# A change to a kernel

A Trainium2 kernel in raw Bass. Each change is traced through the code before it is run; then its result is given, and at the end why.

## The inputs

From the reference program:

~~~python
D_MODEL = 1024
BATCH = 1
SEQ = 512
DEPTH = 1
PLE_DIM = 256
D_RG = D_MODEL // 2
RG_BLOCKS = 8
RG_BLOCK = D_RG // RG_BLOCKS
CONV_WIDTH = 4
RG_C = 8.0
D_HG = D_MODEL // 2
HG_HEAD_DIM = 128
HG_HEADS = D_HG // HG_HEAD_DIM
HG_CHUNK = 64
D_MIX = D_RG + D_HG
D_IN = 2 * D_RG + 4 * D_HG
EPS = 1e-6
DEPTH_2 = 4
CTX_LEN = 256
GRID_W = 64
N_MIXERS = 3
N_CONV_LAYERS = (DEPTH_2 + 2) // N_MIXERS
N_RWKV_LAYERS = (DEPTH_2 + 1) // N_MIXERS
N_ATTN_LAYERS = DEPTH_2 // N_MIXERS
CONV_WIDTH_2 = 31
RWKV_HEAD = 64
RWKV_HEADS = D_MODEL // RWKV_HEAD
DECAY_LORA = 64
ICLR_LORA = 64
ATTN_HEAD = 128
ATTN_Q_HEADS = D_MODEL // 64
ATTN_KV_HEADS = ATTN_Q_HEADS // 2
ATTN_GROUP = ATTN_Q_HEADS // ATTN_KV_HEADS
ATTN_QW = ATTN_Q_HEADS * ATTN_HEAD
ATTN_KVW = ATTN_KV_HEADS * ATTN_HEAD
Q_BLOCK = 128
ROPE_THETA = 10000.0
AXIS_DIM = ATTN_HEAD // 2
NORM_EPS = 1e-6
LN_EPS = 1e-5
GN_EPS = 64e-5
_drawn_inputs = setup_inputs
def setup_inputs(seed=0):
    out = dict(first_inputs(seed))
    for name, value in second_inputs(seed + 1).items():
        if name != "x":
            out[name + "_2"] = value
    return out
def setup_inputs(seed=0):
    import zlib
    import numpy as np
    out = dict(_drawn_inputs(seed))
    spreads = {}
    factors = {'conv_b': 2.735,
     'rg_ba': 8.0,
     'rg_bx': 6.442,
     'hg_lb': 8.0,
     'ple_norm_w': 2.824,
     'b_ple_gate': 2.79,
     'norm_g_2': 2.88,
     'conv_db_2': 4.808,
     'conv_ln_g_2': 5.447,
     'conv_ln_b_2': 6.332,
     'rwkv_w1_2': 8.0,
     'rwkv_w2_2': 8.0,
     'rwkv_a0_2': 3.354,
     'rwkv_a1_2': 2.955,
     'rwkv_a2_2': 2.873,
     'rwkv_ln_g_2': 8.0,
     'rwkv_ln_b_2': 8.0,
     'attn_q_g_2': 8.0,
     'attn_k_g_2': 8.0,
     'final_g_2': 2.864}
    for name, (base, spread) in spreads.items():
        noise = np.random.default_rng([zlib.crc32(name.encode()), seed]).standard_normal(out[name].shape)
        drawn = base * np.exp(spread * noise) if base else spread * noise
        out[name] = jnp.asarray(drawn.astype(out[name].dtype))
    for name, factor in factors.items():
        out[name] = (out[name] * factor).astype(out[name].dtype)
    return out
~~~

## The kernel

This version passes the check below. Parts that the changes do not touch are left out, as marked.

~~~python
from contextlib import ExitStack
import numpy as np
import concourse.bass as bass
from concourse import mybir
P = 128
D = 1024
DT = D // P
TX, TC = 512, 256
TT = TX + TC
CH = 64
NCX, NCC = TX // CH, TC // CH
NSTEP = NCX + NCC
# ... lines 13 to 64 left out
def rope_tables():
    row = np.repeat(np.arange(TX // 64), 64).astype(np.float32)
    col = (np.arange(TX) % 64).astype(np.float32)
    inv = (1.0 / (np.float32(10000.0) ** (np.arange(0, 64, 2, dtype=np.float32) / np.float32(64)))).astype(np.float32)
    ang = np.concatenate([inv[:, None] * row[None]] * 2 + [inv[:, None] * col[None]] * 2, 0).astype(np.float32)
    return np.concatenate([np.cos(ang), np.sin(ang)], 1).astype(np.float32)
def weight_plan():
    plan, start = [], {}
    def stage(name, body, mod=None):
        start[name] = len(plan)
        for n, b in enumerate(body):
            plan.append(b)
            if mod is not None and n < 24:
# ... lines 78 to 124 left out
class Chain:
    def __init__(self, sem):
        self.sem, self.n, self.base = sem, 0, 0
    def inc(self, ins):
        self.n += 1
        ins.then_inc(self.sem, 1)
    def wait(self, eng):
        eng.wait_ge(self.sem, self.base + self.n)
    def link(self, eng, ins):
        self.inc(ins)
        self.wait(eng)
def two_blocks(nc, xT, pT, ctxT, vectors, consts, rope, weights, outT, stop=None, dump=None):
# ... lines 137 to 145 left out
    with ctx:
# ... lines 147 to 171 left out
        def C(name, k=0, n=None):
            a = CT[name][0] + k
            return CON[:, a:a + (CT[name][1] if n is None else n)]
# ... lines 175 to 193 left out
        def vtt(o, a, b, op=ALU.mult):
            return nc.vector.tensor_tensor(o, a, b, op)
        def vts(o, a, s1, s2=None, op0=ALU.mult, op1=None):
            if s2 is None:
# ... lines 198 to 211 left out
        def mod_finish(layer):
            b = V("mod_b_2", 24 * layer, 24).rearrange("p (m o) -> p m o", o=1).broadcast_to([P, 24, 2])
            dlink(vtt(MODL[:, layer], PMOD, b, ALU.add))
        def mod_gain(layer):
            g = V("norm_g_2", 8 * layer, 8).rearrange("p (m o) -> p m o", o=1).broadcast_to([P, 8, 2])
            dlink(stt(GA, MODL[:, layer, 8:16], 1.0, g, ALU.add, ALU.mult))
# ... lines 218 to 298 left out
        with nc.Block() as block:
# ... lines 300 to 302 left out
            def _(v):
# ... lines 304 to 312 left out
                dlink(vts(t2, E_, 2.0, None, ALU.add))
# ... lines 314 to 316 left out
                dlink(vts(t1, t3, 1.0 / 19, 1.0 / 17, ALU.mult, ALU.add))
                for q in (15, 13, 11, 9, 7, 5, 3, 1):
                    dlink(vtt(t1, t1, t3))
                    dlink(vts(t1, t1, 1.0 / q, None, ALU.add))
                dlink(stt(t1, t1, 2.0, t2, ALU.mult, ALU.mult))
                dlink(vts(t0, t0, 0.0, None, ALU.max))
                dlink(vtt(t1, t1, t0, ALU.add))
# ... lines 324 to 326 left out
                dlink(vtt(t2, a0, a1, ALU.add))
# ... lines 328 to 389 left out
        with nc.Block() as block:
# ... lines 391 to 394 left out
            def _(v):
                mod_finish(0)
                for m in range(4):
                    dlink(vts(XC[:, m, :], XAP[:, m, 3:3 + TX], V("conv_w", 12 + m), V("conv_b", m), ALU.mult, ALU.add))
                    for j in range(3):
                        ins = stt(XC[:, m, :], XAP[:, m, j:j + TX], V("conv_w", 4 * j + m), XC[:, m, :], ALU.mult, ALU.add)
# ... lines 401 to 428 left out
        with nc.Block() as block:
# ... lines 430 to 438 left out
            def _(v):
                for m in range(4):
                    v.wait_ge(tanh_ready, m + 1)
                    dlink(vtt(RG[:, m, :], AG[:, m, :], AG[:, m, :]))
                    stt(TH[:, m, :], RG[:, m, :], 1.0, TH[:, m, :], ALU.add, ALU.mult).then_inc(root_asked, 1)
                    dlink(vtt(IG[:, m, :], IG[:, m, :], XC[:, m, :]))
                for m in range(4):
# ... lines 446 to 448 left out
                    dlink(nc.vector.tensor_tensor_scan(XC[:, m, :], AG[:, m, :], IG[:, m, :], 0.0, ALU.mult, ALU.add))
# ... lines 450 to 466 left out
        with nc.Block() as block:
            @block.vector
            def _(v):
                for m in range(4):
                    dlink(nc.vector.tensor_tensor_scan(BC[:, m, :], CMASK, SF[:, m, :], 0.0, ALU.mult, ALU.add))
# ... lines 472 to 521 left out
        with nc.Block() as block:
# ... lines 523 to 542 left out
            def _(v):
                for h in range(4):
                    dlink(nc.vector.memset(ST[:, h, 0, :], 0.0))
                    v.wait_ge(ds_done, 2 * h + 2)
                    for n in range(NCX - 1):
                        o = 2048 + (n % 2) * 512 + (n // 2) * P
                        ins = stt(ST[:, h, n + 1, :], ST[:, h, n, :], EB[:, h, n * CH + CH - 1:n * CH + CH], PS[:, o:o + P], ALU.mult, ALU.add)
# ... lines 550 to 579 left out
        def add_products(stage, rhs, width, gate):
            freed = sem("freed")
            halves = [(0, TX, 0), (TX, TT, 1)][:1 if width == TX else 2]
            with nc.Block() as block:
# ... lines 584 to 593 left out
                def _(v):
                    for m in range(DT):
                        v.wait_ge(blocks_done, START[stage] + m + 1)
                        for a, b, c in halves:
                            p = PS[:, (m % 2) * 1024 + a:(m % 2) * 1024 + b]
                            if gate is None:
                                vtt(X[:, m, a:b], p, X[:, m, a:b], ALU.add).then_inc(freed, 1)
                            else:
                                stt(X[:, m, a:b], p, gate(m, c), X[:, m, a:b], ALU.mult, ALU.add).then_inc(freed, 1)
# ... lines 603 to 624 left out
        with nc.Block() as block:
# ... lines 626 to 651 left out
            def _(v):
                for m in range(DT):
# ... lines 654 to 657 left out
                    dlink(vtt(X[:, m, 0:TX], X[:, m, 0:TX], GT[:, m, :], ALU.add))
# ... lines 659 to 667 left out
        def conv_layer(layer, j_, width, next_mod):
# ... lines 669 to 682 left out
            step = 2 if next_mod is not None else 1
            nh = len(halves)
            with nc.Block() as block:
# ... lines 686 to 689 left out
                def _(pe):
                    for m in range(DT):
                        for part, read in enumerate((a_read, b_read, g_read)):
# ... lines 693 to 695 left out
                            if next_mod is not None:
# ... lines 697 to 718 left out
                def _(v):
                    for m in range(DT):
                        v.wait_ge(s_free, nh * (m + 1))
                        pieces = [(0, TX, yoff[0]), (TX, TT, yoff[1])] if nh == 2 else [(0, TX // 2, yoff[0]), (TX // 2, TX, yoff[0] + TX // 2)]
                        for t in range(TAPS):
                            for n, (a, b, y) in enumerate(pieces):
                                src = YP[:, m, y + t - PAD:y + t - PAD + b - a]
                                wt = V("conv_dw_2", (j_ * TAPS + t) * DT + m)
                                if t == 0:
                                    ins = vts(Z[:, m, a:b], src, wt, V("conv_db_2", j_ * DT + m), ALU.mult, ALU.add)
                                else:
                                    if n == 0:
                                        dve_chain.wait(v)
                                    ins = stt(Z[:, m, a:b], src, wt, Z[:, m, a:b], ALU.mult, ALU.add)
                                dve_chain.inc(ins)
                        dve_chain.wait(v)
            z_summed, centred = sem("z_summed"), sem("centred")
            with nc.Block() as block:
# ... lines 737 to 746 left out
                def _(v):
                    if next_mod is not None:
# ... lines 749 to 788 left out
        with nc.Block() as block:
            @block.vector
            def _(v):
                for z in (0, TX + 1, TX + 2, TX + TC + 3):
                    dlink(nc.vector.memset(HP[:, :, z:z + 1], 0.0))
                for a, b, c in HALF:
                    n, o = b - a, hoff[c]
                    dlink(vtt(XX[:, :, a:b], HP[:, :, o - 1:o - 1 + n], HP[:, :, o + 1:o + 1 + n], ALU.add))
# ... lines 797 to 808 left out
        with nc.Block() as block:
# ... lines 810 to 813 left out
            def _(v):
                for n, mu in enumerate(lerps):
                    if n >= 2:
                        v.wait_ge(l_used, n - 1)
                    for k in range(DT):
                        for a, b, c in HALF:
                            ins = stt(L2[:, n % 2, k, a:b], XX[:, k, a:b], V("rwkv_mu_2", mu * DT + k),
                                      HP[:, k, hoff[c]:hoff[c] + b - a], ALU.mult, ALU.add)
# ... lines 822 to 896 left out
        TINV = [take(NSTEP, P) for _ in range(2)]
        BKT = [take(NSTEP, 2, CH) for _ in range(2)]
        UV = [take(NSTEP, 2, CH) for _ in range(2)]
        AV = [take(NSTEP, CH) for _ in range(2)]
        AR = [take(NSTEP, 2, CH) for _ in range(2)]
        EBC = [take(NSTEP) for _ in range(2)]
        BK = take(NSTEP, 2, CH)
        VS = take(TT + 2 * CH)
        BON, BONV, GATE = take(TT), take(TT), take(TT)
        O2 = take(2, TT)
        KK, A_, B_, C_, D_, E_, F_ = (take(TT) for _ in range(7))
        OS = take(TT)
        ST = take(2, CH)
        RS = take(CH)
        PC = take(6)
        PCF = take(2)
        IN = X.rearrange("p k t -> p (k t)").rearrange("p (q t) -> p q t", q=8)
        GU = 3
        grp = [{n: take(GU, P) for n in ("AT", "PQ", "PT", "T1", "NT0", "NT1")} for _ in range(2)]
        CM = take(TT)
        NSUP = NSTEP // (2 * GU)
        NLV = 5
        loaded, y_out = sem("pair_loaded"), sem("y_out")
        m_sem = {n: sem(n) for n in ("dve_prep", "kk_ready", "kk_squared", "kk_summed", "kk_logged", "kk_root", "b_ready", "exp_ready",
                                     "a_laid", "a_turned", "dve_inv", "n_masked", "p_ready", "t_done", "t_copied", "up_done",
                                     "pt_added", "state_ready", "r_done", "r_added", "u_done", "u_low", "u_high",
                                     "s_done", "o_done", "o_copied")}
        q_sem = {n: sem(n) for n in ("dve_q", "ar_ready", "v_ready", "v_turned", "v_copied", "g_done", "g_masked", "bk_decayed",
                                     "av_done", "bk_turned", "bonus_done",
                                     "f_dve", "f_summed", "f_act", "bonus_read")}
        def chunk3(t):
            return t.rearrange("p (n t) -> p n t", t=CH)
        def bank(n, w=512):
            return PS[:, n * 512:n * 512 + w]
        HS = (slice(0, 64), slice(64, 128))
        def prep_vector(v, d, i):
            ch = Chain(m_sem["dve_prep"])
            if d == 0:
                v.wait_ge(loaded, i * 16 + 16)
                for q, n in enumerate(("rwkv_k_k_2", "rwkv_k_a_2", "rwkv_r_k_2", "rwkv_ln_g_2", "rwkv_ln_b_2")):
                    ch.link(v, nc.vector.tensor_copy(PC[:, q:q + 1], VEC[:, bass.ds(i + VT[n][0], 1)]))
                ch.link(v, vts(PC[:, 5:6], PC[:, 1:2], -1.0, 1.0, ALU.mult, ALU.add))
                vts(KK, IN[:, 1, :], PC[:, 0:1]).then_inc(m_sem["kk_ready"], 1)
                yield
            ch.link(v, vts(B_, IN[:, 4 + d, :], -float(np.exp(-0.5))))
            yield
            o = 1 if d == 0 else -1
            ch.link(v, nc.vector.tensor_tensor_scan(C_[:, ::o], CM, B_[:, ::o], 0.0, ALU.mult, ALU.add))
            yield
            vtt(B_, C_, B_, ALU.subtract).then_inc(m_sem["b_ready"], 1)
            yield
            ch.link(v, vts(A_, IN[:, 6 + d, :], PC[:, 1:2], PC[:, 5:6], ALU.mult, ALU.add))
            yield
            ch.link(v, vtt(A_, A_, IN[:, 1, :]))
            yield
            if d == 0:
                ch.link(v, nc.vector.tensor_copy(BON, A_))
            else:
                ch.link(v, vtt(BON, BON, A_, ALU.add))
                yield
                ch.link(v, stt(BON, IN[:, 0, :], PC[:, 2:3], BON, ALU.mult, ALU.mult))
            yield
            v.wait_ge(m_sem["exp_ready"], 3)
            for h in range(2):
                ch.link(v, vtt(BK[HS[h], :, 1 - h, :], chunk3(A_)[HS[h]], chunk3(E_)[HS[h]]))
                yield
            if d == 0:
                v.wait_ge(m_sem["kk_root"], 1)
                ch.link(v, vtt(KK, KK, OS))
                yield
            ch.link(v, vtt(A_, KK, IN[:, 6 + d, :]))
            yield
            for h in range(2):
                ch.inc(vtt(BK[HS[h], :, h, :], chunk3(A_)[HS[h]], chunk3(E_)[HS[h]]))
                yield
        def prep_scalar(a, d):
            if d == 0:
                a.wait_ge(m_sem["kk_ready"], 1)
                act(F_, KK, ACT.Square).then_inc(m_sem["kk_squared"], 1)
                yield
                for n, (lo, hi) in enumerate(((0, 512), (512, TT))):
                    a.wait_ge(m_sem["kk_summed"], n + 1)
                    act(OS[:, lo:hi], bank(4 + n, hi - lo), ACT.Ln, bias=EPSC[1e-12]).then_inc(m_sem["kk_logged"], 1)
                    yield
                a.wait_ge(m_sem["kk_logged"], 2)
                act(OS, OS, ACT.Exp, scale=-0.5).then_inc(m_sem["kk_root"], 1)
                yield
            else:
                yield
                yield
                yield
            a.wait_ge(m_sem["b_ready"], 1)
            act(E_, C_, ACT.Exp, scale=-1.0).then_inc(m_sem["exp_ready"], 1)
            yield
            act(F_, B_, ACT.Exp).then_inc(m_sem["exp_ready"], 1)
            yield
            act(D_, C_, ACT.Exp).then_inc(m_sem["exp_ready"], 1)
            yield
        def prep_tensor(pe, d):
            if d == 0:
                pe.wait_ge(m_sem["kk_squared"], 1)
                mm(bank(4), C("ones64"), F_[:, 0:512]).then_inc(m_sem["kk_summed"], 1)
                mm(bank(5, TT - 512), C("ones64"), F_[:, 512:TT]).then_inc(m_sem["kk_summed"], 1)
                yield
        identb = C("ident").rearrange("p (o t) -> p o t", o=1).broadcast_to([P, GU, P])
        def maskb(level):
            return C("inv_mask", level * P, P).rearrange("p (o t) -> p o t", o=1).broadcast_to([P, GU, P])
        def bank3(n):
            return bank(n, GU * P).rearrange("p (q t) -> p q t", q=GU)
        INV_SLOTS = NSUP * (2 + 4 * NLV)
        def inv_tensor(pe, d, kk_beside):
            for s in range(NSUP):
                for e in range(2):
                    g, n = grp[e], 2 * s + e
                    pe.wait_ge(m_sem["a_laid"], n + 1)
                    for q in range(GU):
                        last = nc.tensor.transpose(bank(3 * e)[:, q * P:q * P + P], g["AT"][:, q, :], C("ident"))
                    last.then_inc(m_sem["a_turned"], 1)
                    yield
                for lv in range(NLV):
                    for e in range(2):
                        g, n = grp[e], (s * NLV + lv) * 2 + e
                        pe.wait_ge(m_sem["n_masked"], n + 1)
                        pe.wait_ge(m_sem["p_ready"], n + 1)
                        for q in range(GU):
                            last = mm(bank(3 * e)[:, q * P:q * P + P], g[f"NT{lv % 2}"][:, q, :], g["PQ"][:, q, :])
                        last.then_inc(m_sem["t_done"], 1)
                        yield
# ... lines 1025 to 1030 stand in the diff
                            last = mm(bank(3 * e + 1)[:, q * P:q * P + P], g["T1"][:, q, :], g["PT"][:, q, :])
                        if lv < NLV - 1:
                            for q in range(GU):
                                last = mm(bank(3 * e + 2)[:, q * P:q * P + P], g["PT"][:, q, :], g["T1"][:, q, :])
                        last.then_inc(m_sem["up_done"], 1)
                        yield
        def inv_pool(gp):
            for s in range(NSUP):
                for lv in range(NLV):
                    for e in range(2):
                        g, n = grp[e], (s * NLV + lv) * 2 + e
                        if lv == 0:
                            gp.wait_ge(m_sem["a_laid"], 2 * s + e + 1)
                        if n >= 4:
                            gp.wait_ge(m_sem["t_done"], n - 3)
                        nc.gpsimd.tensor_tensor(g[f"NT{lv % 2}"], g["AT"], maskb(lv + 1), ALU.mult).then_inc(m_sem["n_masked"], 1)
        def inv_scalar(a):
            for s in range(NSUP):
                yield
                yield
                for lv in range(NLV):
                    for e in range(2):
                        n = (s * NLV + lv) * 2 + e
                        a.wait_ge(m_sem["t_done"], n + 1)
                        act(grp[e]["T1"], bank3(3 * e), ACT.Copy).then_inc(m_sem["t_copied"], 1)
                        yield
                    yield
                    yield
        def inv_vector(v, d):
            ch = Chain(m_sem["dve_inv"])
            for s in range(NSUP):
                for e in range(2):
                    g, n = grp[e], 2 * s + e
                    if s >= 1:
                        v.wait_ge(m_sem["n_masked"], s * 2 * NLV)
                    us = slice(GU * n, GU * n + GU)
                    ch.link(v, nc.vector.tensor_copy(g["AT"][0:64, :, 0:64], GM[d][0:64, us, 0, 0:64]))
                    nc.vector.tensor_copy(g["AT"][64:128, :, 64:128], GM[d][64:128, us, 1, 64:128]).then_inc(m_sem["a_laid"], 1)
                    v.wait_ge(m_sem["a_laid"], n + 1)
                    ch.link(v, vtt(g["PT"], g["AT"], maskb(0)))
                    ch.link(v, vtt(g["PT"], g["PT"], identb, ALU.add))
                    v.wait_ge(m_sem["a_turned"], n + 1)
                    ch.link(v, vtt(g["PQ"], bank3(3 * e), maskb(0)))
                    vtt(g["PQ"], g["PQ"], identb, ALU.add).then_inc(m_sem["p_ready"], 1)
                    yield
                for lv in range(NLV):
                    yield
                    yield
# ... lines 1079 to 1091 stand in the diff
        R_, U_, S_ = (PS[:, 6 * 512 + n * CH:6 * 512 + n * CH + CH] for n in range(3))
        O_ = PS[:, 7 * 512:7 * 512 + CH]
        CHAIN_SLOTS = 3 * NSTEP
        def chain_tensor(pe, d):
            for st in range(NSTEP):
                u = chunk_of(d, st)
                S = ST[:, st % 2, :]
                pe.wait_ge(m_sem["state_ready"], st + 1)
                for h in range(2):
                    last = mm(R_[HS[h]], AR[d][HS[h], u, 0, :], S[HS[h]])
                last.then_inc(m_sem["r_done"], 1)
                yield
                pe.wait_ge(m_sem["r_added"], st + 1)
                mm(U_, TINV[d][:, u, :], RS).then_inc(m_sem["u_done"], 1)
                yield
                pe.wait_ge(m_sem["u_low"], st + 1)
                pe.wait_ge(m_sem["u_high"], st + 1)
                for h in range(2):
                    last = mm(S_[HS[h]], BKT[d][:, u, h, :], UV[d][:, u, h, :])
                last.then_inc(m_sem["s_done"], 1)
                if st >= 1:
                    pe.wait_ge(m_sem["o_copied"], st)
                for h in range(2):
                    rc = slice(64, 128) if h == 0 else slice(0, 64)
                    mm(O_[HS[h]], UV[d][:, u, h, :], GM[d][:, u, h, rc], True, False)
                    last = mm(O_[HS[h]], S[HS[h]], AR[d][HS[h], u, 1, :], False, True)
                last.then_inc(m_sem["o_done"], 1)
                yield
        def chain_vector(v, d):
            nc.vector.memset(ST[:, 0, :], 0.0).then_inc(m_sem["state_ready"], 1)
            for st in range(NSTEP):
                u = chunk_of(d, st)
                v.wait_ge(m_sem["r_done"], st + 1)
                vtt(RS, R_, AV[d][:, u, :], ALU.add).then_inc(m_sem["r_added"], 1)
                yield
                v.wait_ge(m_sem["u_done"], st + 1)
                nc.vector.tensor_copy(UV[d][0:64, u, 0, :], U_[0:64]).then_inc(m_sem["u_low"], 1)
                yield
                v.wait_ge(m_sem["s_done"], st + 1)
                if st >= 1:
                    v.wait_ge(m_sem["o_done"], st)
                v.wait_ge(m_sem["state_ready"], st + 1)
                stt(ST[:, (st + 1) % 2, :], ST[:, st % 2, :], EBC[d][:, u:u + 1], S_, ALU.mult, ALU.add).then_inc(m_sem["state_ready"], 1)
                yield
        def chain_scalar(a, d):
            for st in range(NSTEP):
                u = chunk_of(d, st)
                yield
                a.wait_ge(m_sem["u_done"], st + 1)
                act(UV[d][64:128, u, 1, :], U_[64:128], ACT.Copy).then_inc(m_sem["u_high"], 1)
                yield
                a.wait_ge(m_sem["o_done"], st + 1)
                act(O2[:, d, u * CH:u * CH + CH], O_, ACT.Copy).then_inc(m_sem["o_copied"], 1)
                yield
        def advance(gen):
            return next(gen, None) if gen is not None else None
        def interleave(inv, chain, prep):
            done = 0
            for t in range(INV_SLOTS if inv is not None else CHAIN_SLOTS):
                advance(inv)
# ... lines 1152 to 1158 stand in the diff
                    pass
        def long_block(inv_d, chain_d, prep_d, i, load):
            with nc.Block() as block:
                @block.sync
                def _(sp):
                    if load is not None:
                        sp.wait_ge(y_out, load * 16)
                        sp.dma_start(IN, rwkv_dram[bass.ds(load, 1)].rearrange("a q p t -> p (a q) t")).then_inc(loaded, 16)
                @block.tensor
                def _(pe):
                    interleave(None if inv_d is None else inv_tensor(pe, inv_d, prep_d == 0), None if chain_d is None else chain_tensor(pe, chain_d),
                               None if prep_d is None else prep_tensor(pe, prep_d))
                @block.vector
                def _(v):
                    interleave(None if inv_d is None else inv_vector(v, inv_d), None if chain_d is None else chain_vector(v, chain_d),
                               None if prep_d is None else prep_vector(v, prep_d, i))
                @block.scalar
                def _(a):
                    interleave(None if inv_d is None else inv_scalar(a), None if chain_d is None else chain_scalar(a, chain_d),
                               None if prep_d is None else prep_scalar(a, prep_d))
                @block.gpsimd
                def _(gp):
                    for s in q_sem.values():
                        gp.sem_clear(s)
                    if inv_d is not None:
                        inv_pool(gp)
        def products_block(d):
            with nc.Block() as block:
                @block.vector
                def _(v):
                    ch = Chain(q_sem["dve_q"])
                    if d == 0:
                        nc.vector.tensor_copy(VS[:, CH:CH + TT], IN[:, 2, :]).then_inc(q_sem["v_ready"], 1)
                    vtt(AR[d][:, :, 1, :], chunk3(IN[:, 0, :]), chunk3(D_)).then_inc(q_sem["ar_ready"], 1)
                    stt(AR[d][:, :, 0, :], chunk3(KK), -1.0, chunk3(F_), ALU.mult, ALU.mult).then_inc(q_sem["ar_ready"], 1)
                    at = CH - 1 if d == 0 else 0
                    ch.link(v, nc.vector.tensor_copy(EBC[d].rearrange("p (n o) -> p n o", o=1), chunk3(D_)[:, :, at:at + 1]))
                    for g in range(3):
                        for h in range(2):
                            n = 2 * g + h
                            v.wait_ge(q_sem["g_done"], n + 1)
                            m = C("wkv_mask", d * 256 + h * P, P).rearrange("p (o t) -> p o t", o=1).broadcast_to([P, 4, P])
                            vtt(GM[d][:, 4 * g:4 * g + 4, h, :], bank(2 * (g % 2) + h).rearrange("p (q t) -> p q t", q=4), m).then_inc(q_sem["g_masked"], 1)
                    e = EBC[d].rearrange("p (n o) -> p n o", o=1).broadcast_to([P, NSTEP, P])
                    b = BK.rearrange("p n s t -> p n (s t)")
                    vtt(b, b, e).then_inc(q_sem["bk_decayed"], 1)
                    if d == 1:
                        v.wait_ge(q_sem["bonus_done"], 1)
                        vtt(BONV, PS[:, 3072:3072 + TT], VS[:, CH:CH + TT])
                        nc.vector.tensor_copy(GATE, IN[:, 3, :])
                        nc.vector.tensor_copy(PCF, PC[:, 3:5])
                    v.wait_ge(q_sem["av_done"], 1)
                    nc.vector.tensor_copy(AV[d], chunk3(PS[:, 2048:2048 + TT]))
                @block.tensor
                def _(pe):
                    if d == 0:
                        pe.wait_ge(q_sem["v_ready"], 1)
                    for h in range(2):
                        idh = CON[HS[h], CT["ident"][0] + 64 * h:CT["ident"][0] + 64 * h + 64]
                        for c in range(NSTEP):
                            o = (4 + 2 * h) * 512 + c * CH
                            last = nc.tensor.transpose(PS[:, o:o + CH], VS[HS[h], (c + h) * CH:(c + h) * CH + P], idh)
                        last.then_inc(q_sem["v_turned"], 1)
                    pe.wait_ge(q_sem["ar_ready"], 2)
                    for g in range(3):
                        for h in range(2):
                            if g == 2:
                                pe.wait_ge(q_sem["g_masked"], h + 1)
                            o = 1 if h == 0 else -1
                            for q in range(4):
                                u = 4 * g + q
                                last = mm(bank(2 * (g % 2) + h)[:, q * P:q * P + P], BK[HS[h], u].rearrange("p s t -> p (s t)"), AR[d][HS[h], u, ::o, :])
                            last.then_inc(q_sem["g_done"], 1)
                    pe.wait_ge(q_sem["v_copied"], 2)
                    if d == 1:
                        product(PS[:, 3072:3072 + TT], C("ones64"), BON, TT, True, True).then_inc(q_sem["bonus_done"], 1)
                    pe.wait_ge(q_sem["g_masked"], 6)
                    for u in range(NSTEP):
                        for h in range(2):
                            kr = HS[1 - h]
# ... lines 1239 to 1259 left out
        def readout_block(dst):
            SQ_, RT_ = A_, B_
            with nc.Block() as block:
                @block.vector
                def _(v):
                    ch = Chain(q_sem["f_dve"])
                    ch.link(v, vtt(OS, O2[:, 0, :], O2[:, 1, :], ALU.add))
                    v.wait_ge(q_sem["f_summed"], 1)
                    ch.link(v, stt(OS, PS[:, 0:TT], -1.0 / CH, OS, ALU.mult, ALU.add))
                    v.wait_ge(q_sem["f_act"], 3)
                    ch.link(v, vtt(OS, OS, RT_))
                    ch.link(v, vts(OS, OS, PCF[:, 0:1], PCF[:, 1:2], ALU.mult, ALU.add))
                    ch.link(v, vtt(OS, OS, BONV, ALU.add))
                    ch.inc(vtt(OS, OS, GATE))
# ... lines 1274 to 1392 left out
        with nc.Block() as block:
# ... lines 1394 to 1424 left out
            def _(v):
                mod_finish(3)
                for n in range(NT_ + 1):
# ... lines 1428 to 1431 left out
                    if n >= 1:
# ... lines 1433 to 1435 left out
                        dve_chain.inc(vtt(SN_[m % 2], PS[:, 2048 + (m % 2) * 512:2048 + (m % 2) * 512 + 512], ROPE[:, 1, :]))
                        vtt(x_[:, 0:TX], x_[:, 0:TX], ROPE[:, 0, :]).then_inc(rotated, 1)
                        dve_chain.wait(v)
                        v.wait_ge(rotated, m + 1)
                        dlink(vtt(x_[:, 0:TX], x_[:, 0:TX], SN_[m % 2], ALU.add))
# ... lines 1441 to 1516 left out
        with nc.Block() as block:
# ... lines 1518 to 1533 left out
            def _(v):
                for m in range(DT):
                    v.wait_ge(blocks_done, START["attnout"] + 2 * m + 2)
                    stt(X[:, m, 0:TX], PS[:, (m % 2) * 512:(m % 2) * 512 + 512], MODL[:, 2, 16 + m, 0:1], X[:, m, 0:TX],
                        ALU.mult, ALU.add).then_inc(added, 1)
# ... lines 1539 to 1598 left out
~~~

## The check

Each version is built for the chip and then run in the instruction-level simulator with its race detector on. The run must end, and the outputs must be finite and agree with the reference within bounds. A version can fail by a data race, a semaphore race, a deadlock, NaN or inf, wrong values, a read of memory that it has not written, or a refusal by the build. The simulator fills memory that was never written with NaN and refuses most reads of bytes that still belong to an earlier tile.

## Change 1, to the kernel above

~~~diff
--- before.py
+++ after.py
@@ -1025,6 +1025,8 @@
                     for e in range(2):
                         g, n = grp[e], (s * NLV + lv) * 2 + e
                         pe.wait_ge(m_sem["t_copied"], n + 1)
+                        if lv > 0:
+                            pe.wait_ge(m_sem["pt_added"], 2 * (s * (NLV - 1) + lv - 1) + e + 1)
                         if kk_beside and n == 1:
                             pe.wait_ge(m_sem["kk_logged"], 2)
                         for q in range(GU):
@@ -1079,13 +1081,14 @@
                     for e in range(2):
                         g, n = grp[e], (s * NLV + lv) * 2 + e
                         v.wait_ge(m_sem["up_done"], n + 1)
+                        if lv > 0:
+                            v.wait_ge(m_sem["pt_added"], 2 * (s * (NLV - 1) + lv - 1) + e + 1)
                         if lv == NLV - 1:
                             u0 = GU * (2 * s + e)
                             ch.inc(vtt(TINV[d][:, u0:u0 + GU, :], bank3(3 * e + 1), g["PT"], ALU.add))
                         else:
-                            ch.inc(vtt(g["PT"], bank3(3 * e + 1), g["PT"], ALU.add))
                             vtt(g["PQ"], bank3(3 * e + 2), g["PQ"], ALU.add).then_inc(m_sem["p_ready"], 1)
-                            ch.wait(v)
+                            vtt(g["PT"], bank3(3 * e + 1), g["PT"], ALU.add).then_inc(m_sem["pt_added"], 1)
                         yield
         def chunk_of(d, st):
             return (NCX + st) % NSTEP if d == 0 else NSTEP - 1 - st
@@ -1152,7 +1155,7 @@
                 while chain is not None and done * INV_SLOTS < (t + 1) * CHAIN_SLOTS:
                     advance(chain)
                     done += 1
-                if t % 2 == 0:
+                if inv is None or (t % (2 + 4 * NLV) >= 2 and (t % (2 + 4 * NLV) - 2) % 4 < 2):
                     advance(prep)
             for gen in (inv, chain, prep):
                 for _ in gen or ():
~~~

### Trace

1. The diff, hunk by hunk.
 - Hunk 1: in `inv_tensor`, the `up_done` stage gains a wait on `pt_added` when `lv > 0`. That stage reads T1 and PT and writes banks 3e+1 and 3e+2.
 - Hunk 2: `inv_vector` gains the same wait. The PQ add now comes before the PT add, the PT add increments `pt_added` instead of the `dve_inv` chain, and `ch.wait(v)` goes.
 - Hunk 3: `interleave` changes the slots where `prep` advances. With `inv` present they were even t; now t%22 must be at least 2 with (t%22-2)%4 < 2. Without `inv`, prep advances every slot.

2. Are the `pt_added` counts right? Each s increments it at lv 0..3 for two e, 8 in all. At s=0, lv=1, e=0 the wait is 2*0+0+1 = 1, the first add. At s=0, lv=4, e=1 it is 2*3+2 = 8. At s=1, lv=1, e=0 it is 2*4+1 = 9, the first add of s=1. Each wait names exactly the add of lv-1, and `pt_added` is an existing entry of `m_sem`.

3. Does the earlier `p_ready` expose PT or bank 3e+1? `p_ready` releases the next T matmul, which reads NT and PQ and writes bank 3e. The next reader of PT and writer of bank 3e+1 is the up stage, closed by hunk 1's wait. Bank 3e+2 is read by the PQ add, and `p_ready` gates PE's next level.

4. What did the removed `ch.wait(v)` protect? It covered the PT add before the next PT access. Levels above 0 now wait `pt_added`. At lv=4 the TINV add still uses `ch.inc`, and the next s starts with `ch.link` on AT, which waits for the whole chain count before PT is rewritten. PQ's previous write is covered because `up_done` n+1 follows PE's `p_ready` n+1 wait. The data order holds.

5. Slots under hunk 3, with NSTEP = 12, GU = 3, NSUP = 2, NLV = 5, period 22. Prep advances at t = 2, 3, 6, 7, 10, 11, ... In each slot the inv piece is issued before the prep piece.

6. PE with prep d=0 beside inv. t=0, 1: transposes. t=2: T matmul n=0, then prep, which waits `kk_squared` 1 and writes banks 4 and 5 with two `kk_summed` increments. t=3: T matmul n=1. t=4: up n=0. t=5: up n=1, where `if kk_beside and n == 1: pe.wait_ge(m_sem["kk_logged"], 2)` stands before bank 4 is overwritten. t=6: T matmul n=2, giving `t_done` 3.

7. Is `kk_squared` available for PE at t=2? DVE at t=0, 1 lays AT and PQ using the transposes, and at t=2 issues `kk_ready`. ACT at t=2 copies T1 for n=0, then squares KK into F_. This closes without a cycle.

8. Where does ACT make `kk_logged` 2? `prep_scalar` yields after the Square and after each Ln. Advance 1 (t=2) is Square. Advance 2 (t=3) is Ln on bank 4, giving `kk_logged` 1. Advance 3 is Ln on bank 5, giving 2, and the next permitted slot is t=6, since (4-2)%4 = 2 and (5-2)%4 = 3 are both excluded.

9. What does ACT issue first at t=6? `inv_scalar` uses two yields (t=0, 1), copies n=0, 1 (t=2, 3), then two yields (t=4, 5). At t=6 it is at lv=1, e=0, n=2: `a.wait_ge(m_sem["t_done"], n + 1)`, that is `t_done` >= 3. That wait precedes the second Ln on ACT.

10. The loop is closed: PE at n=1 waits for `kk_logged` 2; ACT issues that Ln only after `t_done` 3; PE produces `t_done` 3 after the wait it is held at. The Trainium skill describes the ScalarE queue as strict FIFO and matmuls as staying in program order, so neither side can pass its wait. In the old schedule prep advanced at t=0, 2, 4, so the second Ln stood before t=6.

11. Does such a block exist? The `long_block` calls are left out. The `kk_beside` parameter, passed as `prep_d == 0`, serves only an inverse beside prep 0. Stale counts cannot rescue it if the semaphores restart at each block, as waits like `a_laid` n+1 require; the clearing lines are not shown.

12. Could the chain generator supply either increment? Its waits and increments use `r_done`, `u_done`, `s_done`, `o_done` and kin, never `t_done` or `kk_logged`. It cannot break the cycle.

13. Weighing: the new `pt_added` ordering looks sound. The altered prep slots put the second Ln behind a wait that depends on it, on every schedule. The forecast is a deadlock in the first block that runs prep 0 beside an inverse.

Verdict before the run: it deadlocks (chance of passing: 4 in 100).

### Result

The version deadlocked.

~~~text
DeadlockException: Deadlock detected!
simulate(): machine quiescent with 47 timeline(s) still parked — deadlock:
  core 0 I-6872: parked on SemWait { wait: SyncWait { sync_type: semaphore, id: 175, ant_name: Some("kk_logged_76"), wait_mode: sem_ge_imm, wait_value: Some(2), wait_reg: None }, receive_overhead_ns: 29 }
  core 0 I-7313: parked on SemWait { wait: SyncWait { sync_type: semaphore, id: 186, ant_name: Some("up_done_87"), wait_mode: sem_ge_imm, wait_value: Some(2), wait_reg: None }, receive_overhead_ns: 7 }
  core 0 I-7529: parked on SemWait { wait: SyncWait { sync_type: semaphore, id: 184, ant_name: Some("t_done_85"), wait_mode: sem_ge_imm, wait_value: Some(3), wait_reg: None }, receive_overhead_ns: 8 }
[cut]
~~~

## Trying a fix

Step 10 found this loop. The first line printed, `kk_logged` at 2, is its PE wait; `t_done` at 3 is its ACT wait before the second Ln; `up_done` at 2 is DVE waiting behind PE. The rest of the message is cut.

~~~diff
--- before.py
+++ after.py
@@ -978,5 +978,5 @@
                     a.wait_ge(m_sem["kk_summed"], n + 1)
                     act(OS[:, lo:hi], bank(4 + n, hi - lo), ACT.Ln, bias=EPSC[1e-12]).then_inc(m_sem["kk_logged"], 1)
-                    yield
+                yield
                 a.wait_ge(m_sem["kk_logged"], 2)
                 act(OS, OS, ACT.Exp, scale=-0.5).then_inc(m_sem["kk_root"], 1)
~~~

Both Lns now stand at t=3; PE's kk matmuls stand at t=2, so `kk_logged` reaches 2 before ACT's wait at t=6. The E_ activation moves to t=7, where DVE issues `b_ready`, and D_ at t=11 precedes DVE's `exp_ready` wait at t=15. The prep slots and `pt_added` waits stay. No count changes. The remaining risk is a race in the new PQ and PT order that the deadlock hid, or a dependence in a left-out line. Chance of passing: 88 in 100.

The patched version passed the check.

The run confirms that with both Lns at t=3 the check passes; the patched version was not run on a chip. The printed line for `t_done` at 3 names no engine, and `inv_pool` at n = 6 waits for the same count; ACT's wait is the one that closes the loop. The patch cures the fault and keeps the `pt_added` waits and the new prep slots. It gives up the separate slot for the second Ln. The slot condition in `interleave` is another place to mend. The pass supports the `pt_added` order only together with this patch, since no run tested those hunks alone.

## Why change 1 failed

The rule comes from the code: each engine's stream meets its waits in issue order, so an increment must not stand behind a wait that depends on it. Before the change, the even prep slots put the second Ln ahead of the inverse's next level. A chip would hang too, since a wait nothing can satisfy is a hang cause in the Trainium skill's page on debugging hangs.

The trace in hindsight. The forecast was right. Steps 6, 8, 9 and 10 decided it, and they hold. The message also shows DVE's wait on `up_done`, which the trace did not forecast. Step 11 took the block pairing from `kk_beside`, since the `long_block` calls are left out; the result settles that such a block runs. Its view that the semaphores restart at each block rested on clearing lines not shown. Steps 2 to 4, on `pt_added`, are supported by the simulator pass of the patched version, which keeps those lines; nothing was run on a chip.

To carry over. When a change moves the slots at which interleaved generators advance, list for each engine the issue order of the waits and increments that cross between the generators, and check that no increment stands on its engine behind a wait that cannot pass, directly or through other engines, until that increment has been made.
